# A change to a kernel

A Trainium2 kernel in Tile for eight cores. Each change is traced through the code before it is run; then its result is given, and at the end why.

## The inputs

From the reference program:

~~~python
D_MODEL = 1024
BATCH = 1
SEQ = 512
DEPTH = 1
CHUNK = 64
Q_BLOCK = 64
ROPE_THETA = 500000.0
EPS = 1e-6
A_HEADS = 8
A_HEAD_DIM = 64
A_WIDTH = A_HEADS * A_HEAD_DIM
IDX_HEADS = 16
IDX_DIM = 64
TOPK_MAX = 256
B_HEADS = 4
B_HEAD_DIM = 128
B_WIDTH = B_HEADS * B_HEAD_DIM
CONV_WIDTH = 4
IN_SIZES = (
    A_WIDTH, A_WIDTH, A_WIDTH, A_WIDTH,
    IDX_HEADS * IDX_DIM, IDX_DIM, IDX_HEADS,
    B_WIDTH, B_WIDTH, B_WIDTH, B_WIDTH, B_WIDTH,
    B_HEADS, B_HEADS,
    D_MODEL, D_MODEL,
)
N_IN = sum(IN_SIZES)
kernel_name = 'hybrid_dsa_mlstm_gated_merge'
_drawn_inputs = setup_float32
def setup_float32(seed: int = 0) -> dict:
    key = jax.random.key(0)
    ks = jax.random.split(key, 12)
    f32 = jnp.float32
    x = jax.random.normal(ks[0], (BATCH, SEQ, D_MODEL), f32)
    norm_g = 1.0 + 0.05 * jax.random.normal(ks[1], (DEPTH, D_MODEL), f32)
    w_in = jax.random.normal(ks[2], (DEPTH, D_MODEL, N_IN), f32) * D_MODEL ** -0.5
    conv_w = jax.random.normal(ks[3], (DEPTH, CONV_WIDTH, 2 * B_WIDTH), f32) * CONV_WIDTH ** -0.5
    conv_b = 0.02 * jax.random.normal(ks[4], (DEPTH, 2 * B_WIDTH), f32)
    b_igate = 0.1 * jax.random.normal(ks[5], (DEPTH, B_HEADS), f32)
    b_fgate = 3.0 + 3.0 * jax.random.uniform(ks[6], (DEPTH, B_HEADS), f32)
    head_norm_g = 1.0 + 0.05 * jax.random.normal(ks[7], (DEPTH, B_WIDTH), f32)
    w_branch_a = jax.random.normal(ks[8], (DEPTH, A_WIDTH, D_MODEL), f32) * A_WIDTH ** -0.5
    w_branch_b = jax.random.normal(ks[9], (DEPTH, B_WIDTH, D_MODEL), f32) * B_WIDTH ** -0.5
    w_out = jax.random.normal(ks[10], (DEPTH, D_MODEL, D_MODEL), f32) * D_MODEL ** -0.5
    final_norm_g = 1.0 + 0.05 * jax.random.normal(ks[11], (D_MODEL,), f32)
    return {'x': x, 'norm_g': norm_g, 'w_in': w_in, 'conv_w': conv_w, 'conv_b': conv_b,
            'b_igate': b_igate, 'b_fgate': b_fgate, 'head_norm_g': head_norm_g,
            'w_branch_a': w_branch_a, 'w_branch_b': w_branch_b, 'w_out': w_out,
            'final_norm_g': final_norm_g}
def setup_float32(seed=0):
    import zlib
    import numpy as np
    out = dict(_drawn_inputs(seed))
    spreads = {}
    factors = {'conv_b': 8.0, 'b_igate': 8.0, 'head_norm_g': 3.752}
    for name, (base, spread) in spreads.items():
        noise = np.random.default_rng([zlib.crc32(name.encode()), seed]).standard_normal(out[name].shape)
        drawn = base * np.exp(spread * noise) if base else spread * noise
        out[name] = __import__('jax').numpy.asarray(drawn.astype(out[name].dtype))
    for name, factor in factors.items():
        out[name] = (out[name] * factor).astype(out[name].dtype)
    return out
def setup_inputs():
    return {k: jnp.asarray(v).astype(jnp.bfloat16) for k, v in setup_float32(0).items()}
~~~

## The kernel

This version passes the check below. Parts that the changes do not touch are left out, as marked.

~~~python
import numpy as np
import ml_dtypes
import concourse.bass as bass
import concourse.tile as tile
from concourse import mybir
BF = mybir.dt.bfloat16
F32 = mybir.dt.float32
ACT = mybir.ActivationFunctionType
OP = mybir.AluOpType
AX = mybir.AxisListType
GROUPS = [list(range(8))]
BIG = 1e30
NIT = 9
SPAN_LO, SPAN = 2.65, 4.4
O_AQ, O_AK, O_AV, O_AZ = 0, 512, 1024, 1536
O_IQ, O_IK, O_IW = 2048, 3072, 3136
O_BQ, O_BK, O_BV, O_BZ, O_BO = 3152, 3664, 4176, 4688, 5200
O_BI, O_GA, O_GB = 5712, 5720, 6744
NCF = 8 + 3 * NIT
def input_shard_spec():
    return {}
def _consts():
# ... lines 23 to 30 left out
    rot = np.zeros((128, 128), np.float32)
# ... lines 32 to 44 left out
    adm = np.zeros((8, 512), np.float32)
    cm = np.zeros((8, 128, 256), np.float32)
    cf = np.zeros((8, 128, NCF), np.float32)
    s = np.arange(512)
    for S in range(8):
        adm[S] = np.where(s < 64 * (S + 1), 0.0, -BIG)
        t = 64 * S + np.arange(64)
        for st in range(4):
            ss = st * 128 + np.arange(128)
# ... lines 54 to 57 left out
        st = SPAN * 3.0 ** -(np.arange(NIT) + 1.0)
        cf[S, :, 3:5] = (384.5, 256.5)
        cf[S, :, 5:7] = (st[0] - SPAN_LO, 2 * st[0] - SPAN_LO)
        cf[S, :, 7:7 + NIT] = st
        dl = np.append(st[1:] - st[:-1], -st[-1])
        cf[S, :, NCF - 1] = 0.125 if S < 4 else 1.0
        cf[S, :, 7 + NIT:NCF - 1] = np.stack([dl, 2 * dl], 1).reshape(-1)
    c["adm"] = adm.astype(bf)
    c["cm"] = cm.reshape(1024, 256).astype(bf)
    c["cf"] = cf.reshape(1024, NCF)
    sel = np.zeros((96, 256), np.float32)
    for b in (0, 32, 64):
        sel[b:b + 4] = np.repeat(np.eye(4, dtype=np.float32)[:, :, None], 64, 2).reshape(4, 256)
    c["sel"] = sel
    return c
def kernel(tc, ins, outs):
    nc = tc.nc
    x, w_in = ins["x"], ins["w_in"]
    out = outs[0]
    cst = {k: nc.inline_tensor(v, name="cst_" + k) for k, v in _consts().items()}
    pid = nc.partition_id()
    with tc.sbuf_pool(name="per", bufs=1) as per, tc.sbuf_pool(name="wk", bufs=2) as wk, \
            tc.psum_pool(name="ps", bufs=8) as psp, tc.manual_schedule():
        def pp(shape, dt=F32):
            return psp.tile(shape, dt, name="pp", tag="pp", bufs=4)
        def pq(shape, dt=F32):
            return psp.tile(shape, dt, name="pq", tag="pq", bufs=3)
        def p1(shape, dt=F32):
            return psp.tile(shape, dt, name="p1", tag="p1", bufs=1)
        def T(shape, dt, name, tag=None):
            return per.tile(shape, dt, name=name, tag=tag or name)
        V, S, G, PE = nc.vector, nc.scalar, nc.gpsimd, nc.tensor
        def dep(inst, on):
            if on is not None:
                tc.add_manual_dep(inst.ins, on.ins.name,
                                  mybir.DependencyInfo(mybir.DependencyClass.Sync, mybir.DependencyReason.DATA), reason="after exchange")
            return inst
        def load(dst, src, eng=None, on=None):
            return dep((eng or nc.sync).dma_start(out=dst, in_=src), on)
        wv = w_in[0].rearrange("(k p) c -> p k c", p=128)
        def wload(dst, off, n, own=True, on=None):
            load(dst, wv[:, :, bass.ds(pid * n + off, n)] if own else wv[:, :, off:off + n], on=on)
        identt = T([128, 128], BF, "identt")
        S.dma_start(out=identt[:], in_=cst["ident"][:, :])
        grow = T([8, 128], BF, "grow")
        S.dma_start(out=grow[:], in_=ins["norm_g"][0, :].rearrange("(k p) -> k p", p=128))
        S.preload_act_table_set("natural_log_exp_and_others")
        ident = identt[:]
        mats = T([128, 384], BF, "mats")
        rot, emat, trib = mats[:, 0:128], mats[:, 128:256], mats[:, 256:384]
# ... lines 108 to 110 left out
        pwm = p1([128, 512])
        for _ in range(5):
            PE.matmul(pwm[:], warm[:, 0:128], warm[:], start=True, stop=True)
        bdq = T([128, 8, 2, 64], BF, "bdq")
        G.memset(bdq[:], 0.0)
        rowsm = T([8, 128], BF, "rowsm")
        G.memset(rowsm[:], 2.0)
        half = T([128, 1], F32, "half")
        G.memset(half[:], 0.5)
        u = T([128, 515], BF, "u")
        G.memset(u[:, 0:3], 0.0)
        AFT = T([128, 4, 3, 32], F32, "AFT")
        G.memset(AFT[:], 0.0)
        pre = T([128, 4, 4], F32, "pre")
        G.memset(pre[:], 0.0)
        bda = T([128, 4, 2, 64], BF, "bda")
        G.memset(bda[:], 0.0)
        xt = [T([128, 1024], BF, f"xt{k}") for k in range(4)]
        for k in range(4):
            load(xt[k][:], x[0, k * 128:(k + 1) * 128, :])
        w_iq = T([128, 8, 128], BF, "w_iq")
        wload(w_iq[:], O_IQ, 128)
        load(mats[:], cst["mats"][:, :])
        w_ik = T([128, 8, 2, 64], BF, "w_ik")
        wload(w_ik[:, :, 0, :], O_IK, 64, own=False)
        cs = T([128, 2, 512], BF, "cs")
        load(cs[:], cst["cs"][:, :, :])
        w_iw = T([128, 8, 16], BF, "w_iw")
        wload(w_iw[:], O_IW, 16, own=False)
        w_bif = T([128, 8, 8], BF, "w_bif")
        wload(w_bif[:], O_BI, 8, own=False)
        cf = T([128, NCF], F32, "cf")
# ... lines 143 to 150 stand in the diff
        V.memset(ones_b[:], 1.0)
        mean_b = T([128, 128], BF, "mean_b")
        V.memset(mean_b[:], 1.0 / 128)
        epsb = T([128, 2], F32, "epsb")
        V.memset(epsb[:, 0:1], 1e-6)
        V.memset(epsb[:, 1:2], 4e-6)
        LN = T([96, 128], F32, "LN")
        V.memset(LN[:], 0.0)
        V.memset(LN[32:36, :], -1.0)
        V.memset(LN[64:68, :], -1.0)
        lnsc = T([128, 1], F32, "lnsc")
        V.memset(lnsc[:], float(np.log(128.0 ** -0.5 / 4)))
        gf = T([128, 8], F32, "gf")
        pg = pq([128, 8], BF)
        PE.transpose(pg[:], grow[:], ident[0:8, 0:8])
        V.tensor_copy(out=gf[:], in_=pg[:])
        xg = T([128, 8, 512], BF, "xg")
        ss = T([128, 4], F32, "ss")
        sqj = T([128, 1024], BF, "sqj")
        for k in range(4):
            S.activation(sqj[:], xt[k][:], ACT.Square, accum_out=ss[:, k:k + 1])
# ... lines 172 to 178 stand in the diff
                if hf == 0 or kt < 4:
                    V.tensor_scalar(out=d_, in0=s_, scalar1=gf[:, kt:kt + 1], scalar2=None, op0=OP.mult)
                else:
                    S.activation(d_, s_, ACT.Copy, scale=gf[:, kt:kt + 1])
        def proj(p, w, src, c0=0, n=512, ks=range(8)):
            for kt in ks:
                PE.matmul(p, w(kt), src[:, kt, c0:c0 + n], start=kt == 0, stop=kt == 7)
        def flat(w):
            return lambda kt: w[:, kt].rearrange("p a d -> p (a d)")
        qi = T([128, 512], BF, "qi")
        wq_ = lambda kt: w_iq[:, kt, :]
        piq = [pq([128, 256]) for _ in range(2)]
# ... lines 191 to 215 stand in the diff
        identf = T([128, 128], F32, "identf")
        trif = T([128, 128], F32, "trif")
# ... lines 218 to 224 stand in the diff
            V.tensor_tensor(out=rt[h][1][:], in0=prr[h][:], in1=cs[:, 1, c], op=OP.mult)
            V.tensor_tensor(out=qi[:, c], in0=rt[h][0][:], in1=rt[h][1][:], op=OP.add)
        with tc.collective(replica_groups=GROUPS, shared_outs=[bdq[:]], sems=1, stream="i") as cc:
            (s0,) = cc.sems
            n = 0
            for h in range(2):
                n += cc.remote_dma_broadcast_einops(bdq[64 * h:64 * h + 64, :, h, :], qi[64 * h:64 * h + 64, :], remote_sem=s0,
                                                    rearrange="R p (S t) -> S p R t")
            cc.wait_inc(s0, n, acquire=[bdq[:]])
            e1 = cc.last_trigger
        rbc = T([128, 512], BF, "rbc")
        S.copy(rbc[:], prb[:])
        rawk = T([128, 512], BF, "rawk")
        S.copy(rawk[:], pik[:])
        piw = pq([128, 8, 2])
        for kt in range(8):
            PE.matmul(piw[:].rearrange("p a b -> p (a b)"), xo2[:, kt].rearrange("p a t -> p (a t)"), w_iw[:, kt, :], start=kt == 0, stop=kt == 7)
        prk = pp([128, 512])
        PE.matmul(prk[:], rot, rawk[:], start=True, stop=True)
        pg8 = pq([128, 4, 8])
# ... lines 245 to 252 stand in the diff
        rk = [T([128, 512], BF, f"rk{a}") for a in range(2)]
# ... lines 254 to 263 stand in the diff
        V.tensor_scalar(out=wd[:, 0, :], in0=emat, scalar1=wsel[:, 0:1], scalar2=None, op0=OP.mult)
        V.tensor_tensor(out=gT[:], in0=gT[:], in1=gbias[:].unsqueeze(1).broadcast_to([128, 4, 8]), op=OP.add)
        for a in range(1, 8):
            if a % 2:
# ... lines 268 to 307 stand in the diff
            PE.matmul(prs[r][:], bdq[:, r].rearrange("p h t -> p (h t)"), ki[:], start=True, stop=True)
            rls[r] = wk.tile([128, 512], BF, name="rl", bufs=4)
            if r in (1, 2, 4, 5, 7):
                S.activation(rls[r][:], prs[r][:], ACT.Relu)
            else:
# ... lines 313 to 343 stand in the diff
        hmul(7)
        sc_back(4)
        sc_front(7)
        for r in (5, 6, 7):
            sc_back(r)
        S.preload_act_table_set("exp_and_others")
# ... lines 350 to 355 stand in the diff
        V.bn_aggr(out=mv[:], in_=st6[:])
        sd = T([128, 1], F32, "sd")
        G.tensor_tensor(out=sd[:], in0=mv[:, 1:2], in1=half[:], op=OP.pow)
        scm = T([128, 512], F32, "scm")
        V.tensor_tensor(out=scm[:], in0=psc[:], in1=admb[:], op=OP.add)
# ... lines 361 to 375 stand in the diff
        va_all = T([128, 8, 4, 64], BF, "va_all")
        qkb = T([128, 512], BF, "qkb")
        pcb = T([128, 512], F32, "pcb")
        th = T([128, 512], F32, "th")
        qkb_all = T([128, 8, 512], BF, "qkb_all")
        vb_all = T([128, 8, 4, 64], BF, "vb_all")
        zz = T([128, 512], BF, "zz")
# ... lines 383 to 510 stand in the diff
        for it in range(NIT):
# ... lines 512 to 517 stand in the diff
                V.tensor_tensor(out=T12c[:], in0=T12c[:], in1=cf[:, 2:3].broadcast_to([128, 2]), op=OP.add)
            if it in fill_v:
                fill_v[it]()
            if it in fill_a:
                fill_a[it]()
            nb = wk.tile([128, 1], F32, name="nb")
            V.scalar_tensor_tensor(out=j2[:], in0=cnt[:], scalar=1.0, in1=cf[:, 3:5], op0=OP.mult, op1=OP.is_le, accum_out=nb[:])
            T12 = wk.tile([128, 2], F32, name="T12")
# ... lines 526 to 563 stand in the diff
                S.copy(PTs[j][:], ppts[j][:])
            else:
                V.tensor_copy(out=PTs[j][:], in_=ppts[j][:])
        def pvm(j):
            for h in range(2):
# ... lines 569 to 632 stand in the diff
        pya = pp([128, 8, 64])
# ... lines 634 to 644 stand in the diff
        mga = T([128, 8, 64], F32, "mga", tag="xt2")
        mgb = T([128, 8, 64], F32, "mgb", tag="xt3")
        mg = T([128, 8, 64], BF, "mg")
        for m in range(8):
            for k in range(4):
                PE.matmul(pyb[m // 4][:, m % 4, :], wb[:, k, m * 128:(m + 1) * 128], hb[:, k, :], start=k == 0, stop=k == 3)
        V.tensor_tensor(out=mga[:].rearrange("p m t -> p (m t)"), in0=pya[:].rearrange("p m t -> p (m t)"), in1=sga[:], op=OP.mult)
        for hf in range(2):
            q = slice(4 * hf, 4 * hf + 4)
            c = slice(256 * hf, 256 * hf + 256)
            V.tensor_tensor(out=mgb[:, q].rearrange("p m t -> p (m t)"), in0=pyb[hf][:].rearrange("p m t -> p (m t)"), in1=sgb[:, c], op=OP.mult)
            V.tensor_tensor(out=mg[:, q], in0=mga[:, q], in1=mgb[:, q], op=OP.add)
        for k in range(8):
            for nh in range(2):
                PE.matmul(pf[64 * nh:64 * nh + 64, :], mg[:, k, :], wo[:, k, nh * 512:(nh + 1) * 512], start=False, stop=k == 7)
        junk2 = T([128, 512], BF, "junk2", tag="rk0")
        fs = T([128, 1], F32, "fs")
        S.activation(junk2[:], pf[:], ACT.Square, accum_out=fs[:])
        pfs = pq([128, 1])
        PE.matmul(pfs[:], ematf[:], fs[:], start=True, stop=True)
        fr = T([128, 1], F32, "fr")
        S.activation(fr[:], pfs[:], ACT.Ln, scale=1.0 / 1024, bias=epsb[:, 0:1])
        S.activation(fr[:], fr[:], ACT.Exp, scale=-0.5)
        fo = T([128, 512], BF, "fo")
        V.scalar_tensor_tensor(out=fo[:], in0=pf[:], scalar=fr[:], in1=fng[:], op0=OP.mult, op1=OP.mult)
        fo_all = T([128, 8, 512], BF, "fo_all", tag="hT")
        with tc.collective(replica_groups=GROUPS, shared_outs=[fo_all[:]], sems=1, stream="i") as cc:
            (s0,) = cc.sems
            n = cc.remote_dma_broadcast_einops(fo_all[:], fo[:], remote_sem=s0, repeat="R p c -> S p R c")
            cc.wait_inc(s0, n, acquire=[fo_all[:]])
        for nh in range(2):
            (nc.sync if nh else nc.scalar).dma_start(out=out[0].rearrange("(r t) d -> t r d", r=8)[:, :, nh * 512:(nh + 1) * 512], in_=fo_all[64 * nh:64 * nh + 64])
~~~

## The check

Each version is built for the chip and then run in the instruction-level simulator with its race detector on. The run must end, and the outputs must be finite and agree with the reference within bounds. A version can fail by a data race, a semaphore race, a deadlock, NaN or inf, wrong values, a read of memory that it has not written, or a refusal by the build. The simulator fills memory that was never written with NaN and refuses most reads of bytes that still belong to an earlier tile. Tile gives a tile its slot at its first write; tiles of one tag take their slots in the order in which the code first writes them, while other ready work may be reordered; a deadlock over slots is found when the kernel is built. The race detector takes semaphore waits and drains, with what follows from them, as order. Queue order serves between TensorE's matmuls and transposes, except in the row-tile case below; on another engine it does not order a compute instruction's write after an earlier compute instruction's read, whatever the distance. It also counts as data races, when nothing orders them, two engines on one PSUM bank and 32-partition quadrant, reads included; two matmuls from different row tiles of one tiling mode into one bank and quadrant; and two Pool instructions in which different Q7 cores both read or both write the same 16 partitions, the cores being counted from each operand's start partition. A wait on an engine's compute instruction covers its earlier compute instructions. Most reads of SBUF or PSUM bytes last written under another tensor's name are refused, padding included.

## Change 1, to the kernel above

~~~diff
--- before.py
+++ after.py
@@ -143,8 +143,11 @@
         load(cf[:], cst["cf"][bass.ds(pid * 128, 128), :])
         load(gbias[:, 0:4], ins["b_igate"][0, :].unsqueeze(0).broadcast_to([128, 4]))
         load(gbias[:, 4:8], ins["b_fgate"][0, :].unsqueeze(0).broadcast_to([128, 4]))
-        w_qk = T([128, 8, 128], BF, "w_qk")
-        wload(w_qk[:], O_AQ, 128)
+        w_bqk = T([128, 8, 128], BF, "w_bqk")
+        wload(w_bqk[:], O_BQ, 128)
+        load(rowsm[0:4, :], ins["conv_w"][0][:, bass.ds(pid * 128, 128)])
+        load(rowsm[4:5, :], ins["conv_b"][:, bass.ds(pid * 128, 128)])
+        load(rowsm[5:6, 64:128], ins["head_norm_g"][:, bass.ds(pid * 64, 64)])
         ones_f = T([128, 128], F32, "ones_f")
         V.memset(ones_f[:], 1.0)
         ones_b = T([128, 128], BF, "ones_b")
@@ -172,7 +175,7 @@
         pts = [[pp([128, 4, 256], BF) for _ in range(2)] for _ in range(2)]
         for hf in range(2):
             for t2 in range(2):
-                for kt in range(8):
+                for kt in ((4, 5, 6, 7, 0, 1, 2, 3) if hf and t2 else range(8)):
                     PE.transpose(pts[hf][kt // 4][:, kt % 4, t2 * 128:(t2 + 1) * 128], xt[2 * hf + t2][:, kt * 128:(kt + 1) * 128], ident)
             for kt in range(8):
                 d_, s_ = xg[:, kt, hf * 256:hf * 256 + 256], pts[hf][kt // 4][:, kt % 4, :]
@@ -191,25 +194,25 @@
         prr = [pp([128, 256]) for _ in range(2)]
         raw = [T([128, 256], BF, f"raw{h}") for h in range(2)]
         rt = [[T([128, 256], BF, f"rt{h}{a}") for a in range(2)] for h in range(2)]
+        dg = T([128, 4, 128], BF, "dg")
         S.activation(ss[:], ss[:], ACT.Ln, scale=1.0 / 1024, bias=epsb[:, 0:1])
         S.activation(ss[:], ss[:], ACT.Exp, scale=-0.5)
+        for k in range(4):
+            V.tensor_scalar(out=dg[:, k], in0=ident, scalar1=ss[:, k:k + 1], scalar2=None, op0=OP.mult)
         proj(piq[0][:], wq_, xg, 0, 256)
         S.copy(raw[0][:], piq[0][:])
-        proj(piq[1][:], wq_, xg, 256, 256, range(4))
+        kperm = (4, 5, 0, 6, 1, 7, 2, 3)
+        for i, kt in enumerate(kperm):
+            PE.matmul(piq[1][:], wq_(kt), xg[:, kt, 256:512], start=i == 0, stop=i == 7)
         PE.matmul(prr[0][:], rot, raw[0][:], start=True, stop=True)
-        proj(piq[1][:], wq_, xg, 256, 256, range(4, 8))
         S.copy(raw[1][:], piq[1][:])
-        dg = T([128, 4, 128], BF, "dg")
-        for k in range(4):
-            V.tensor_scalar(out=dg[:, k], in0=ident, scalar1=ss[:, k:k + 1], scalar2=None, op0=OP.mult)
         G.tensor_copy(out=w_ik[:, :, 1, :], in_=w_ik[:, :, 0, :])
-        pik = pq([128, 512])
-        proj(pik[:], flat(w_ik), xg, ks=range(2))
         prb = pp([128, 512])
         PE.matmul(prb[:], ones_b[:], dg[:].rearrange("p a b -> p (a b)"), start=True, stop=True)
-        proj(pik[:], flat(w_ik), xg, ks=range(2, 4))
+        pik = pq([128, 512])
+        proj(pik[:], flat(w_ik), xg, ks=range(1))
         PE.matmul(prr[1][:], rot, raw[1][:], start=True, stop=True)
-        proj(pik[:], flat(w_ik), xg, ks=range(4, 8))
+        proj(pik[:], flat(w_ik), xg, ks=range(1, 8))
         xo2 = T([128, 8, 2, 64], BF, "xo2")
         for d in range(2):
             G.tensor_copy(out=xo2[:, :, d, :], in_=xg[:, :, bass.ds(pid * 64, 64)])
@@ -218,7 +221,6 @@
         ematf = T([128, 128], F32, "ematf")
         G.tensor_copy(out=identf[:], in_=ident)
         G.tensor_copy(out=trif[:], in_=trib)
-        G.tensor_copy(out=ematf[:], in_=emat)
         for h in range(2):
             c = slice(256 * h, 256 * h + 256)
             V.tensor_tensor(out=rt[h][0][:], in0=raw[h][:], in1=cs[:, 0, c], op=OP.mult)
@@ -245,8 +247,11 @@
         for st in range(4):
             for kt in range(8):
                 PE.matmul(pg8[:, st, :], xg[:, kt, st * 128:(st + 1) * 128], w_bif[:, kt, :], start=kt == 0, stop=kt == 7)
-        pqk = pq([128, 512])
-        proj(pqk[:], lambda kt: w_qk[:, kt, :], xg)
+        psm = p1([128, 8], BF)
+        PE.transpose(psm[:], rowsm[:], ident[0:8, 0:8])
+        pbqk = pq([128, 512])
+        wbq_ = lambda kt: w_bqk[:, kt, :]
+        proj(pbqk[:], wbq_, xg, ks=range(4))
         csr = T([128, 2, 512], BF, "csr")
         V.tensor_tensor(out=csr[:], in0=cs[:], in1=rbc[:].unsqueeze(1).broadcast_to([128, 2, 512]), op=OP.mult)
         ki = T([128, 512], BF, "ki")
@@ -254,10 +259,10 @@
         wsel = T([128, 8], F32, "wsel")
         wtmp = T([128, 8], F32, "wtmp")
         V.tensor_tensor(out=rk[0][:], in0=rawk[:], in1=csr[:, 0, :], op=OP.mult)
+        V.tensor_tensor(out=rk[1][:], in0=prk[:], in1=csr[:, 1, :], op=OP.mult)
+        V.tensor_tensor(out=ki[:], in0=rk[0][:], in1=rk[1][:], op=OP.add)
         V.tensor_scalar(out=wtmp[:], in0=piw[:, :, 1], scalar1=cf[:, 1:2], scalar2=None, op0=OP.mult)
         V.scalar_tensor_tensor(out=wsel[:], in0=piw[:, :, 0], scalar=cf[:, 0:1], in1=wtmp[:], op0=OP.mult, op1=OP.add)
-        V.tensor_tensor(out=rk[1][:], in0=prk[:], in1=csr[:, 1, :], op=OP.mult)
-        V.tensor_tensor(out=ki[:], in0=rk[0][:], in1=rk[1][:], op=OP.add)
         gT = T([128, 4, 8], F32, "gT")
         V.tensor_tensor(out=gT[:], in0=pg8[:], in1=ss[:].unsqueeze(2).broadcast_to([128, 4, 8]), op=OP.mult)
         wd = T([128, 8, 128], BF, "wd")
@@ -268,40 +273,46 @@
                 S.activation(wd[:, a, :], emat, ACT.Copy, scale=wsel[:, a:a + 1])
             else:
                 V.tensor_scalar(out=wd[:, a, :], in0=emat, scalar1=wsel[:, a:a + 1], scalar2=None, op0=OP.mult)
+        smf = T([128, 8], F32, "smf")
+        cbh = T([128, 2], F32, "cbh")
+        V.tensor_copy(out=smf[:], in_=psm[:])
+        V.tensor_scalar(out=cbh[:], in0=smf[:, 4:6], scalar1=0.5, scalar2=None, op0=OP.mult)
         fa = T([128, 4, 4], F32, "fa")
         S.activation(fa[:], gT[:, :, 4:8], ACT.Abs)
         S.activation(fa[:], fa[:], ACT.Exp, scale=-1.0)
         S.activation(fa[:], fa[:], ACT.Ln, bias=1.0)
         lfT = T([128, 4, 4], F32, "lfT")
         hT = T([128, 8, 512], BF, "hT")
-        for kt in range(5):
-            G.tensor_tensor(out=hT[:, kt, :], in0=xg[:, kt, :], in1=rbc[:], op=OP.mult)
-        w_v = T([128, 8, 2, 64], BF, "w_v")
-        w_bqk = T([128, 8, 128], BF, "w_bqk")
-        wload(w_bqk[:], O_BQ, 128, on=e1)
-        load(rowsm[0:4, :], ins["conv_w"][0][:, bass.ds(pid * 128, 128)])
-        load(rowsm[4:5, :], ins["conv_b"][:, bass.ds(pid * 128, 128)])
-        load(rowsm[5:6, 64:128], ins["head_norm_g"][:, bass.ds(pid * 64, 64)])
+        cdg = T([128, 4, 128], BF, "cdg")
+        for tap in range(4):
+            G.tensor_scalar(out=cdg[:, tap], in0=ident, scalar1=smf[:, tap:tap + 1], scalar2=None, op0=OP.mult)
+        w_qk = T([128, 8, 128], BF, "w_qk")
+        wload(w_qk[:], O_AQ, 128, on=e1)
+        admb = T([128, 512], BF, "admb")
+        load(admb[:], cst["adm"][bass.ds(pid, 1), :].broadcast_to([128, 512]))
         R = T([96, 256], F32, "R")
         load(R[:], cst["sel"][:, :])
-        admb = T([128, 512], BF, "admb")
-        load(admb[:], cst["adm"][bass.ds(pid, 1), :].broadcast_to([128, 512]))
         cm = T([128, 256], BF, "cm")
         load(cm[:], cst["cm"][bass.ds(pid * 128, 128), :])
+        w_v = T([128, 8, 2, 64], BF, "w_v")
         wload(w_v[:, :, 0, :], O_AV, 64)
         wload(w_v[:, :, 1, :], O_BV, 64)
+        w_bo = T([128, 8, 64], BF, "w_bo")
+        wload(w_bo[:], O_BO, 64)
         w_z = T([128, 8, 2, 64], BF, "w_z")
         wload(w_z[:, :, 0, :], O_AZ, 64)
         wload(w_z[:, :, 1, :], O_BZ, 64)
-        w_bo = T([128, 8, 64], BF, "w_bo")
-        wload(w_bo[:], O_BO, 64)
         w_ga = T([128, 8, 128], BF, "w_ga")
         wload(w_ga[:], O_GA, 128)
         w_gb = T([128, 8, 128], BF, "w_gb")
         wload(w_gb[:], O_GB, 128)
+        wa = T([128, 4, 1024], BF, "wa")
+        load(wa[:], ins["w_branch_a"][0].rearrange("(k p) c -> p k c", p=128))
         wb = T([128, 4, 1024], BF, "wb")
         wo = T([128, 8, 1024], BF, "wo")
         wov = ins["w_out"][0].rearrange("(k p) c -> p k c", p=128)
+        xr = T([128, 512], BF, "xr")
+        fng = T([128, 512], BF, "fng")
         prs, rls = {}, {}
         def sc_front(r):
             prs[r] = pp([128, 512])
@@ -313,31 +324,26 @@
                 V.tensor_scalar(out=rls[r][:], in0=prs[r][:], scalar1=0.0, scalar2=None, op0=OP.max)
         def sc_back(r):
             PE.matmul(psc[:], wd[:, r, :], rls[r][:], start=r == 0, stop=r == 7)
-        smf = T([128, 8], F32, "smf")
-        cbh = T([128, 2], F32, "cbh")
+        def hmul(kt, eng=None):
+            (eng or V).tensor_tensor(out=hT[:, kt, :], in0=xg[:, kt, :], in1=rbc[:], op=OP.mult)
         rawq = T([128, 512], BF, "rawq")
         rq = [T([128, 512], BF, f"rq{a}") for a in range(2)]
-        cdg = T([128, 4, 128], BF, "cdg")
         AFs = T([96, 512], F32, "AFs")
         M = T([96, 512], F32, "M")
-        def hmul(kt):
-            V.tensor_tensor(out=hT[:, kt, :], in0=xg[:, kt, :], in1=rbc[:], op=OP.mult)
         psc = pq([128, 512])
         sc_front(0)
         V.scalar_tensor_tensor(out=lfT[:], in0=gT[:, :, 4:8], scalar=0.0, in1=fa[:], op0=OP.min, op1=OP.subtract)
         sc_front(1)
         sc_front(2)
-        hmul(5)
-        S.activation(rawq[:], pqk[:], ACT.Copy, scale=cf[:, NCF - 1:NCF])
-        sc_back(0)
-        sc_front(3)
         V.tensor_copy(out=pre[:, 1], in_=lfT[:, 0])
         V.tensor_tensor(out=pre[:, 2], in0=lfT[:, 0], in1=lfT[:, 1], op=OP.add)
         V.tensor_tensor(out=pre[:, 3], in0=pre[:, 2], in1=lfT[:, 2], op=OP.add)
+        sc_back(0)
+        sc_front(3)
+        hmul(6)
         sc_back(1)
         sc_front(4)
         sc_back(2)
-        hmul(6)
         sc_front(5)
         sc_back(3)
         sc_front(6)
@@ -350,6 +356,7 @@
         pF = p1([128, 4, 4])
         PE.matmul(pF[:], trif[:], lfT[:], start=True, stop=False)
         PE.matmul(pF[:], ones_f[:], pre[:], start=False, stop=True)
+        proj(pbqk[:], wbq_, xg, ks=range(4, 8))
         st6 = T([128, 6], F32, "st6")
         V.bn_stats(out=st6[:], in_=psc[:])
         mv = T([128, 2], F32, "mv")
@@ -361,15 +368,10 @@
         V.tensor_copy(out=AFT[:, :, 2, 0:4], in_=pF[:])
         V.tensor_tensor(out=AFT[:, :, 0:2, 0:4], in0=gT[:, :, 0:4].unsqueeze(2).broadcast_to([128, 4, 2, 4]),
                         in1=AFT[:, :, 2:3, 0:4].broadcast_to([128, 4, 2, 4]), op=OP.subtract)
-        pes = []
-        lnr = [T([128, 4, 64], F32, f"pexp{st}") for st in range(4)]
-        def bexp(st):
-            pd = pp([128, 256])
-            PE.matmul(pd[:], AFs[0:64, st * 128:(st + 1) * 128], R[0:64, :], start=True, stop=False)
-            PE.matmul(pd[:], ident, cm[:, st * 64:st * 64 + 64].unsqueeze(1).broadcast_to([128, 4, 64]), start=False, stop=True)
-            pes.append(pd)
-        def bexp2(st):
-            S.activation(lnr[st][:].rearrange("p j t -> p (j t)"), pes[st][:], ACT.Exp, bias=lnsc[:])
+        for kt in range(6):
+            hmul(kt, G)
+        G.tensor_copy(out=ematf[:], in_=emat)
+        pexp = T([128, 4, 4, 64], F32, "pexp")
         qk = T([128, 512], BF, "qk")
         vv = T([128, 2, 4, 64], BF, "vv")
         qka_all = T([128, 8, 512], BF, "qka_all")
@@ -383,128 +385,133 @@
         bo = T([64, 512], BF, "bo")
         ga = T([128, 512], BF, "ga")
         gb = T([128, 512], BF, "gb")
-        wa = T([128, 4, 1024], BF, "wa")
         thz = T([128, 512], F32, "thz")
         azd = T([128, 8, 64], BF, "azd")
         bzd = T([128, 8, 64], BF, "bzd")
         bod = T([128, 8, 64], BF, "bod")
         ga_all = T([128, 8, 64], BF, "ga_all")
         gb_all = T([128, 8, 64], BF, "gb_all")
-        xr = T([128, 512], BF, "xr")
-        fng = T([128, 512], BF, "fng")
         X = {}
-        G.tensor_tensor(out=rq[0][:], in0=rawq[:], in1=csr[:, 0, :], op=OP.mult)
-        psm = pq([128, 8], BF)
-        PE.transpose(psm[:], rowsm[:], ident[0:8, 0:8])
-        prq = pp([128, 512])
-        PE.matmul(prq[:], rot, rawq[:], start=True, stop=True)
-        pbqk = pp([128, 512])
-        proj(pbqk[:], lambda kt: w_bqk[:, kt, :], hT)
+        def bexp(b):
+            pd = pp([128, 2, 256])
+            for i in range(2):
+                st = 2 * b + i
+                PE.matmul(pd[:, i, :], AFs[0:64, st * 128:(st + 1) * 128], R[0:64, :], start=True, stop=False)
+                PE.matmul(pd[:, i, :], ident, cm[:, st * 64:st * 64 + 64].unsqueeze(1).broadcast_to([128, 4, 64]), start=False, stop=True)
+            X["pd", b] = pd
+        def bexp2(b):
+            S.activation(pexp[:, 2 * b:2 * b + 2].rearrange("p s j t -> p (s j t)"), X["pd", b][:].rearrange("p s c -> p (s c)"), ACT.Exp, bias=lnsc[:])
         pAF = p1([96, 512])
         for st in range(4):
             PE.matmul(pAF[:, st * 128:(st + 1) * 128], AFT[:, st].rearrange("p a b -> p (a b)"), identf[:], start=True, stop=True)
+        pqk = pq([128, 512])
+        wqk_ = lambda kt: w_qk[:, kt, :]
+        proj(pqk[:], wqk_, xg, ks=range(4))
+        pc = pq([128, 512])
+        for tap in range(4):
+            PE.matmul(pc[:], cdg[:, tap], u[:, tap:tap + 512], start=tap == 0, stop=tap == 3)
+        proj(pqk[:], wqk_, xg, ks=range(4, 8))
         pv = pq([128, 4, 2, 64])
-        for st in range(4):
+        def pvp(st):
             for kt in range(8):
                 PE.matmul(pv[:, st].rearrange("p a d -> p (a d)"), xg[:, kt, st * 128:(st + 1) * 128], w_v[:, kt].rearrange("p a d -> p (a d)"), start=kt == 0, stop=kt == 7)
-        def v0():
-            V.tensor_copy(out=smf[:], in_=psm[:])
-            V.tensor_scalar(out=cbh[:], in0=smf[:, 4:6], scalar1=0.5, scalar2=None, op0=OP.mult)
-            V.tensor_tensor(out=rq[1][:], in0=prq[:], in1=csr[:, 1, :], op=OP.mult)
-            for tap in range(4):
-                G.tensor_scalar(out=cdg[:, tap], in0=ident, scalar1=smf[:, tap:tap + 1], scalar2=None, op0=OP.mult)
+        pvp(0)
+        pvp(1)
+        prq = pp([128, 512])
+        PE.matmul(prq[:], rot, rawq[:], start=True, stop=True)
+        pvp(2)
+        pvp(3)
+        bexp(0)
+        bexp(1)
+        pbo = pp([64, 512])
+        proj(pbo[:], lambda kt: w_bo[:, kt, :], hT)
+        sp = T([128, 4, 4, 64], BF, "sp")
+        psss = []
+        for b in range(2):
+            pss = pq([128, 2, 4, 64])
+            for i in range(2):
+                st = 2 * b + i
+                for j in range(4):
+                    PE.matmul(pss[:, i, j, :], qkb_all[:, 4 + j, st * 128:st * 128 + 128], qkb_all[:, j, bass.ds(pid * 64, 64)], start=True, stop=True)
+            psss.append(pss)
+        pls = []
+        for j in range(4):
+            pl = pp([128, 512])
+            PE.matmul(pl[:], bda[:, j].rearrange("p h t -> p (h t)"), qka_all[:, 4 + j, :], start=True, stop=False)
+            pls.append(pl)
+        def spm(b):
+            V.tensor_tensor(out=sp[:, 2 * b:2 * b + 2], in0=psss[b][:], in1=pexp[:, 2 * b:2 * b + 2], op=OP.mult)
         def a0():
             S.copy(AFs[:], pAF[:])
+        def v0():
+            V.tensor_tensor(out=u[:, 3:515], in0=pbqk[:], in1=rbc[:], op=OP.mult)
+        def a1():
+            S.activation(pcb[:], pc[:], ACT.Identity, bias=smf[:, 4:5])
         def v1():
+            V.tensor_tensor_scan(out=M[32:36, :], data0=AFs[32:36, :], data1=AFs[32:36, :], initial=0.0, op0=OP.max, op1=OP.max)
+            for b, src in ((32, M), (64, AFs)):
+                G.tensor_tensor(out=R[b:b + 4, :].rearrange("p (j t) -> p j t", j=4), in0=R[b:b + 4, :].rearrange("p (j t) -> p j t", j=4),
+                                in1=src[b:b + 4, bass.ds(pid * 64, 64)].unsqueeze(1).broadcast_to([4, 4, 64]), op=OP.mult)
+            G.memset(AFs[32:36, :], -1.0)
+        def a2():
+            S.activation(th[:], pcb[:], ACT.Tanh, scale=0.5)
+        def a3():
+            S.activation(rawq[:], pqk[:], ACT.Copy, scale=cf[:, NCF - 1:NCF])
+        def v3():
+            V.scalar_tensor_tensor(out=qkb[:], in0=th[:], scalar=1.0, in1=pcb[:], op0=OP.add, op1=OP.mult)
+            with tc.collective(replica_groups=GROUPS, shared_outs=[qkb_all[:]], sems=1, stream="i") as cc:
+                (s0,) = cc.sems
+                n = cc.remote_dma_broadcast_einops(qkb_all[:], qkb[:], remote_sem=s0, repeat="R p t -> S p R t")
+                cc.wait_inc(s0, n, acquire=[qkb_all[:]])
+                X["e3"] = cc.last_trigger
+        def v4():
+            V.tensor_tensor(out=rq[0][:], in0=rawq[:], in1=csr[:, 0, :], op=OP.mult)
+            V.tensor_tensor(out=rq[1][:], in0=prq[:], in1=csr[:, 1, :], op=OP.mult)
+        def v5():
             V.tensor_tensor(out=qk[:], in0=rq[0][:], in1=rq[1][:], op=OP.add)
             with tc.collective(replica_groups=GROUPS, shared_outs=[qka_all[:]], sems=1, stream="i") as cc:
                 (s0,) = cc.sems
                 n = cc.remote_dma_broadcast_einops(qka_all[:], qk[:], remote_sem=s0, repeat="R p t -> S p R t")
                 cc.wait_inc(s0, n, acquire=[qka_all[:]])
                 X["e2"] = cc.last_trigger
-        def a1():
-            S.copy(u[:, 3:515], pbqk[:])
-            X["pc"] = pp([128, 512])
-            for tap in range(4):
-                PE.matmul(X["pc"][:], cdg[:, tap], u[:, tap:tap + 512], start=tap == 0, stop=tap == 3)
-        def a2():
-            X["pz"] = pp([128, 512])
-            proj(X["pz"][:], flat(w_z), hT)
-        def v2():
-            V.tensor_tensor_scan(out=M[32:36, :], data0=AFs[32:36, :], data1=AFs[32:36, :], initial=0.0, op0=OP.max, op1=OP.max)
-            for b, src in ((32, M), (64, AFs)):
-                G.tensor_tensor(out=R[b:b + 4, :].rearrange("p (j t) -> p j t", j=4), in0=R[b:b + 4, :].rearrange("p (j t) -> p j t", j=4),
-                                in1=src[b:b + 4, bass.ds(pid * 64, 64)].unsqueeze(1).broadcast_to([4, 4, 64]), op=OP.mult)
-            G.memset(AFs[32:36, :], -1.0)
-        def v3():
+        def a5():
+            bexp2(0)
+        def a6():
+            bexp2(1)
+        def v6():
             V.tensor_tensor(out=vv[:].rearrange("p a s d -> p s a d"), in0=pv[:],
                             in1=ss[:].unsqueeze(2).unsqueeze(3).broadcast_to([128, 4, 2, 64]), op=OP.mult)
             with tc.collective(replica_groups=GROUPS, shared_outs=[va_all[:], vb_all[:]], sems=1, stream="i") as cc:
                 (s0,) = cc.sems
-                n = cc.remote_dma_broadcast_einops(va_all[:], vv[:, 0], remote_sem=s0, repeat="R p a t -> S p R a t")
-                n += cc.remote_dma_broadcast_einops(vb_all[:], vv[:, 1], remote_sem=s0, repeat="R p a t -> S p R a t")
+                n = cc.remote_dma_broadcast_einops(vb_all[:], vv[:, 1], remote_sem=s0, repeat="R p a t -> S p R a t")
+                n += cc.remote_dma_broadcast_einops(va_all[:], vv[:, 0], remote_sem=s0, repeat="R p a t -> S p R a t")
                 cc.wait_inc(s0, n, acquire=[va_all[:], vb_all[:]])
                 X["e2b"] = cc.last_trigger
-            for h in range(2):
-                q = slice(64 * h, 64 * h + 64)
-                G.tensor_copy(out=bda[q, :, h, :], in_=qka_all[q, 0:4, bass.ds(pid * 64, 64)])
-        def a3():
-            S.activation(pcb[:], X["pc"][:], ACT.Identity, bias=smf[:, 4:5])
-            X["pbo"] = pq([64, 512])
-            proj(X["pbo"][:], lambda kt: w_bo[:, kt, :], hT)
-        def a4():
-            S.activation(th[:], pcb[:], ACT.Tanh, scale=0.5)
-            X["pga"] = pp([128, 512])
-            proj(X["pga"][:], lambda kt: w_ga[:, kt, :], hT)
-        def v5():
-            V.scalar_tensor_tensor(out=qkb[:], in0=th[:], scalar=1.0, in1=pcb[:], op0=OP.add, op1=OP.mult)
-            with tc.collective(replica_groups=GROUPS, shared_outs=[qkb_all[:]], sems=1, stream="i") as cc:
-                (s0,) = cc.sems
-                n = cc.remote_dma_broadcast_einops(qkb_all[:], qkb[:], remote_sem=s0, repeat="R p t -> S p R t")
-                cc.wait_inc(s0, n, acquire=[qkb_all[:]])
-                X["e3"] = cc.last_trigger
-            load(wa[:], ins["w_branch_a"][0].rearrange("(k p) c -> p k c", p=128), on=X["e3"])
-        def a5():
-            S.activation(thz[:], X["pz"][:], ACT.Tanh, scale=0.5)
-            X["pgb"] = pp([128, 512])
-            proj(X["pgb"][:], lambda kt: w_gb[:, kt, :], hT)
-        def v6():
-            V.scalar_tensor_tensor(out=thz[:], in0=thz[:], scalar=1.0, in1=X["pz"][:], op0=OP.add, op1=OP.mult)
-            G.tensor_scalar(out=zz[:], in0=thz[:], scalar1=cbh[:, 1:2], scalar2=None, op0=OP.mult)
-        def a6():
-            S.activation(bo[:], X["pbo"][:], ACT.Tanh, scale=0.5)
-            bexp(0)
-            bexp(1)
-        def a7():
-            S.activation(ga[:], X["pga"][:], ACT.Tanh, scale=0.5)
-            bexp2(0)
-            bexp(2)
-            bexp(3)
-        def a8():
-            S.activation(gb[:], X["pgb"][:], ACT.Tanh, scale=0.5)
-            with tc.collective(replica_groups=GROUPS, shared_outs=[azd[:], bzd[:], bod[:], ga_all[:], gb_all[:]], sems=1, stream="i") as cc:
-                (s0,) = cc.sems
-                n = 0
-                for h in range(2):
-                    q = slice(64 * h, 64 * h + 64)
-                    for d_, s_ in ((bod, bo[:]), (bzd, zz[64:128, :]), (azd, zz[0:64, :])):
-                        n += cc.remote_dma_broadcast_einops(d_[q], s_, remote_sem=s0, rearrange="R p (S t) -> S p R t")
-                n += cc.remote_dma_broadcast_einops(gb_all[:], gb[:], remote_sem=s0, rearrange="R p (S t) -> S p R t")
-                n += cc.remote_dma_broadcast_einops(ga_all[:], ga[:], remote_sem=s0, rearrange="R p (S t) -> S p R t")
-                cc.wait_inc(s0, n, acquire=[azd[:], bzd[:], bod[:], ga_all[:], gb_all[:]])
-                X["e4"] = cc.last_trigger
-            load(wb[:], ins["w_branch_b"][0].rearrange("(k p) c -> p k c", p=128), on=X["e4"])
+            load(wb[:], ins["w_branch_b"][0].rearrange("(k p) c -> p k c", p=128), on=X["e2b"])
             load(wo[:, 0:4, :], wov[:, 0:4, :])
             load(wo[:, 4:8, :], wov[:, 4:8, :])
             for nh in range(2):
                 load(xr[64 * nh:64 * nh + 64, :], x[0, bass.ds(pid * 64, 64), nh * 512:nh * 512 + 512])
                 load(fng[64 * nh:64 * nh + 64, :], ins["final_norm_g"][nh * 512:nh * 512 + 512].unsqueeze(0).broadcast_to([64, 512]))
-        fill_a = {0: a0, 1: a1, 2: a2, 3: a3, 4: a4, 5: a5, 6: a6, 7: a7, 8: a8}
-        fill_v = {0: v0, 1: v1, 2: v2, 3: v3, 5: v5, 6: v6}
+            for h in range(2):
+                q = slice(64 * h, 64 * h + 64)
+                G.tensor_copy(out=bda[q, :, h, :], in_=qka_all[q, 0:4, bass.ds(pid * 64, 64)])
+        def a7():
+            S.activation(bo[:], pbo[:], ACT.Tanh, scale=0.5)
+            with tc.collective(replica_groups=GROUPS, shared_outs=[bod[:]], sems=1, stream="i") as cc:
+                (s0,) = cc.sems
+                n = 0
+                for h in range(2):
+                    n += cc.remote_dma_broadcast_einops(bod[64 * h:64 * h + 64], bo[:], remote_sem=s0, rearrange="R p (S t) -> S p R t")
+                cc.wait_inc(s0, n, acquire=[bod[:]])
+        def v8():
+            spm(0)
+            spm(1)
+        fill_a = {0: a0, 1: a1, 2: a2, 3: a3, 5: a5, 6: a6, 7: a7}
+        fill_v = {0: v0, 1: v1, 3: v3, 4: v4, 5: v5, 6: v6, 8: v8}
         T12 = wk.tile([128, 2], F32, name="T12")
         V.scalar_tensor_tensor(out=T12[:], in0=cf[:, 5:7], scalar=sd[:], in1=mv[:, 0:1].broadcast_to([128, 2]), op0=OP.mult, op1=OP.add)
         tab = T([128, 3 * NIT], F32, "tab")
-        V.tensor_scalar(out=tab[:], in0=cf[:, 7:NCF - 1], scalar1=sd[:], scalar2=None, op0=OP.mult)
         jv = T([128, 512], BF, "jv")
         ja = T([128, 512], BF, "ja")
         j2 = T([128, 2], F32, "j2")
@@ -512,6 +519,8 @@
             cnt = wk.tile([128, 2], F32, name="cnt")
             S.activation(ja[:], scm[:], ACT.Sign, scale=-1.0, bias=T12[:, 1:2], accum_out=cnt[:, 1:2])
             V.tensor_scalar(out=jv[:], in0=scm[:], scalar1=T12[:, 0:1], scalar2=None, op0=OP.is_lt, op1=OP.add, accum_out=cnt[:, 0:1])
+            if it == 0:
+                V.tensor_scalar(out=tab[:], in0=cf[:, 7:NCF - 1], scalar1=sd[:], scalar2=None, op0=OP.mult)
             T12c = wk.tile([128, 2], F32, name="T12c")
             V.tensor_tensor(out=T12c[:], in0=T12[:], in1=tab[:, NIT + 2 * it:NIT + 2 * it + 2], op=OP.add)
             if it == NIT - 1:
@@ -526,38 +535,31 @@
             V.scalar_tensor_tensor(out=T12[:], in0=nb[:].broadcast_to([128, 2]), scalar=tab[:, it:it + 1], in1=T12c[:], op0=OP.mult, op1=OP.add)
         mb = T([128, 512], BF, "mb")
         V.tensor_scalar(out=mb[:], in0=scm[:], scalar1=T12[:, 0:1], scalar2=-BIG, op0=OP.is_lt, op1=OP.mult)
-        for st in range(1, 4):
-            bexp2(st)
-        S.preload_act_table_set("natural_log_exp_and_others")
-        pls = []
-        for j in range(4):
-            pl = pp([128, 512])
-            PE.matmul(pl[:], bda[:, j].rearrange("p h t -> p (h t)"), qka_all[:, 4 + j, :], start=True, stop=False)
-            pls.append(pl)
-        sp = T([128, 4, 4, 64], BF, "sp")
-        def score_b(st):
-            pss = pq([128, 4, 64])
-            for j in range(4):
-                PE.matmul(pss[:, j, :], qkb_all[:, 4 + j, st * 128:st * 128 + 128], qkb_all[:, j, bass.ds(pid * 64, 64)], start=True, stop=True)
-            V.tensor_tensor(out=sp[:, st], in0=pss[:], in1=lnr[st][:], op=OP.mult)
+        pnm = pq([128, 256])
+        PE.matmul(pnm[:], LN[:], R[:], start=True, stop=True)
         for j in range(4):
             PE.matmul(pls[j][:], ident, mb[:], start=False, stop=True)
+        pden = pq([128, 256])
+        for st in range(4):
+            PE.matmul(pden[:], ones_b[:], sp[:, st].rearrange("p j t -> p (j t)"), start=st == 0, stop=st == 3)
         mx, sm, Ps = {}, {}, {}
         def vmax(j):
             mx[j] = wk.tile([128, 1], F32, name="mx", bufs=4)
             V.tensor_reduce(mx[j][:], pls[j][:], axis=AX.X, op=OP.max, negate=True)
+        def aexp(j):
             Ps[j] = wk.tile([128, 512], BF, name="P", bufs=4)
             sm[j] = wk.tile([128, 1], F32, name="sm", bufs=4)
             S.activation(Ps[j][:], pls[j][:], ACT.Exp, bias=mx[j][:], accum_out=sm[j][:])
         po = p1([128, 4, 64])
-        PTs, ppts = {}, {}
+        PTs, ppts, dgs = {}, {}, {}
+        def vdga(j):
+            V.reciprocal(sm[j][:], sm[j][:])
+            dgs[j] = wk.tile([128, 128], BF, name="dga", bufs=4)
+            V.tensor_scalar(out=dgs[j][:], in0=ident, scalar1=sm[j][:], scalar2=0.5, op0=OP.mult, op1=OP.mult)
         def trans(j):
-            V.reciprocal(sm[j][:], sm[j][:])
-            dga = wk.tile([128, 128], BF, name="dga", bufs=4)
-            V.tensor_scalar(out=dga[:], in0=ident, scalar1=sm[j][:], scalar2=0.5, op0=OP.mult, op1=OP.mult)
             ppts[j] = pp([128, 4, 128])
             for st in range(4):
-                PE.matmul(ppts[j][:, st, :], Ps[j][:, st * 128:(st + 1) * 128], dga[:], start=True, stop=True)
+                PE.matmul(ppts[j][:, st, :], Ps[j][:, st * 128:(st + 1) * 128], dgs[j][:], start=True, stop=True)
         def evac(j, eng):
             PTs[j] = wk.tile([128, 4, 128], BF, name="PT", bufs=4)
             if eng is S:
@@ -569,64 +571,89 @@
                 for st in range(4):
                     PE.matmul(po[64 * h:64 * h + 64, j, :], va_all[:, 2 * j + h, st, :], PTs[j][:, st, 64 * h:64 * h + 64], start=st == 0, stop=st == 3)
         vmax(0)
+        enm = T([128, 256], F32, "enm")
+        S.activation(enm[:], pnm[:], ACT.Exp)
+        aexp(0)
         vmax(1)
+        aexp(1)
+        rden = T([128, 256], F32, "rden")
+        V.tensor_tensor(out=rden[:], in0=pden[:], in1=enm[:], op=OP.abs_max)
+        vdga(0)
         trans(0)
         vmax(2)
-        score_b(0)
-        trans(1)
-        vmax(3)
-        score_b(1)
-        trans(2)
-        score_b(2)
-        score_b(3)
-        evac(0, S)
-        evac(1, V)
-        trans(3)
-        pden = pq([128, 256])
-        for st in range(4):
-            PE.matmul(pden[:], ones_b[:], sp[:, st].rearrange("p j t -> p (j t)"), start=st == 0, stop=st == 3)
-        rden = T([128, 256], F32, "rden")
-        S.activation(rden[:], pden[:], ACT.Abs)
-        pnm = pq([128, 256])
-        PE.matmul(pnm[:], LN[:], R[:], start=True, stop=True)
-        V.tensor_scalar(out=rden[:], in0=rden[:], scalar1=1.1e-19, scalar2=None, op0=OP.max)
-        S.activation(rden[:], rden[:], ACT.Ln)
-        pvm(0)
-        pvm(1)
+        aexp(2)
         pnum = pq([128, 4, 64])
         for j in range(4):
             for hf in range(2):
                 for st in range(4):
                     PE.matmul(pnum[64 * hf:64 * hf + 64, j, :], vb_all[:, 2 * j + hf, st, :], sp[:, st, j, :], start=st == 0, stop=st == 3)
-        evac(2, S)
-        V.tensor_tensor(out=rden[:], in0=rden[:], in1=pnm[:], op=OP.max)
-        S.activation(rden[:], rden[:], ACT.Exp, scale=-1.0)
-        evac(3, V)
-        pvm(2)
-        pvm(3)
+        vdga(1)
+        trans(1)
+        V.reciprocal(rden[:], rden[:])
+        vmax(3)
+        pz = pp([128, 512])
+        proj(pz[:], flat(w_z), hT, ks=range(4))
+        vdga(2)
+        trans(2)
+        aexp(3)
+        proj(pz[:], flat(w_z), hT, ks=range(4, 8))
+        evac(0, S)
         sgo = T([128, 4, 64], F32, "sgo")
         for h in range(2):
             q = slice(64 * h, 64 * h + 64)
             G.tensor_scalar(out=sgo[q], in0=bod[q, h::2, :], scalar1=1.0, scalar2=None, op0=OP.add)
-        sga = T([128, 512], F32, "sga", tag="xt0")
-        sgb = T([128, 512], F32, "sgb", tag="xt1")
-        G.tensor_scalar(out=sgb[:], in0=gb_all[:].rearrange("p r t -> p (r t)"), scalar1=1.0, scalar2=0.5, op0=OP.add, op1=OP.mult)
-        G.tensor_scalar(out=sga[:], in0=ga_all[:].rearrange("p r t -> p (r t)"), scalar1=1.0, scalar2=0.5, op0=OP.add, op1=OP.mult)
         V.tensor_tensor(out=rden[:], in0=rden[:], in1=sgo[:].rearrange("p j t -> p (j t)"), op=OP.mult)
         y = T([128, 256], BF, "y")
         V.tensor_tensor(out=y[:], in0=pnum[:].rearrange("p j t -> p (j t)"), in1=rden[:], op=OP.mult)
+        vdga(3)
+        trans(3)
         pmu = pq([128, 256])
         PE.matmul(pmu[:], mean_b[:], y[:], start=True, stop=True)
+        S.activation(thz[:], pz[:], ACT.Tanh, scale=0.5)
+        pvm(0)
+        pga = pp([128, 512])
+        proj(pga[:], lambda kt: w_ga[:, kt, :], hT)
+        evac(1, V)
         yc = T([128, 256], F32, "yc")
         V.tensor_tensor(out=yc[:], in0=y[:], in1=pmu[:], op=OP.subtract)
         yq = T([128, 256], BF, "yq")
         S.activation(yq[:], yc[:], ACT.Square)
+        V.scalar_tensor_tensor(out=thz[:], in0=thz[:], scalar=1.0, in1=pz[:], op0=OP.add, op1=OP.mult)
+        V.tensor_scalar(out=zz[:], in0=thz[:], scalar1=cbh[:, 1:2], scalar2=None, op0=OP.mult)
+        with tc.collective(replica_groups=GROUPS, shared_outs=[azd[:], bzd[:]], sems=1, stream="i") as cc:
+            (s0,) = cc.sems
+            n = 0
+            for h in range(2):
+                q = slice(64 * h, 64 * h + 64)
+                for d_, s_ in ((bzd, zz[64:128, :]), (azd, zz[0:64, :])):
+                    n += cc.remote_dma_broadcast_einops(d_[q], s_, remote_sem=s0, rearrange="R p (S t) -> S p R t")
+            cc.wait_inc(s0, n, acquire=[azd[:], bzd[:]])
+        evac(2, S)
+        evac(3, V)
         pvar = pq([128, 256])
         PE.matmul(pvar[:], mean_b[:], yq[:], start=True, stop=True)
+        pgb = pp([128, 512])
+        pvm(1)
+        S.activation(ga[:], pga[:], ACT.Tanh, scale=0.5)
+        proj(pgb[:], lambda kt: w_gb[:, kt, :], hT)
+        pvm(2)
+        pvm(3)
+        S.activation(gb[:], pgb[:], ACT.Tanh, scale=0.5)
+        S.preload_act_table_set("natural_log_exp_and_others")
+        with tc.collective(replica_groups=GROUPS, shared_outs=[ga_all[:], gb_all[:]], sems=1, stream="i") as cc:
+            (s0,) = cc.sems
+            n = cc.remote_dma_broadcast_einops(ga_all[:], ga[:], remote_sem=s0, rearrange="R p (S t) -> S p R t")
+            n += cc.remote_dma_broadcast_einops(gb_all[:], gb[:], remote_sem=s0, rearrange="R p (S t) -> S p R t")
+            cc.wait_inc(s0, n, acquire=[ga_all[:], gb_all[:]])
         rv = T([128, 256], F32, "rv")
         S.activation(rv[:], pvar[:], ACT.Ln, bias=epsb[:, 1:2])
         S.activation(rv[:], rv[:], ACT.Exp, scale=-0.5)
         oz = T([128, 4, 64], BF, "oz")
+        ycz = T([128, 4, 64], F32, "ycz")
+        hb = T([128, 4, 64], BF, "hb")
+        for h in range(2):
+            q = slice(64 * h, 64 * h + 64)
+            V.tensor_tensor(out=ycz[q], in0=yc[q].rearrange("p (j t) -> p j t", j=4), in1=bzd[q, h::2, :], op=OP.mult)
         for h in range(2):
             q = slice(64 * h, 64 * h + 64)
             V.tensor_tensor(out=oz[q], in0=po[q], in1=azd[q, h::2, :], op=OP.mult)
@@ -634,11 +661,11 @@
         for m in range(8):
             for k in range(4):
                 PE.matmul(pya[:, m, :], wa[:, k, m * 128:(m + 1) * 128], oz[:, k, :], start=k == 0, stop=k == 3)
-        V.tensor_tensor(out=yc[:], in0=yc[:], in1=rv[:], op=OP.mult)
-        hb = T([128, 4, 64], BF, "hb")
-        for h in range(2):
-            q = slice(64 * h, 64 * h + 64)
-            V.tensor_tensor(out=hb[q], in0=yc[q].rearrange("p (j t) -> p j t", j=4), in1=bzd[q, h::2, :], op=OP.mult)
+        V.tensor_tensor(out=hb[:].rearrange("p j t -> p (j t)"), in0=ycz[:].rearrange("p j t -> p (j t)"), in1=rv[:], op=OP.mult)
+        sga = T([128, 512], F32, "sga", tag="xt0")
+        sgb = T([128, 512], F32, "sgb", tag="xt1")
+        G.tensor_scalar(out=sga[:], in0=ga_all[:].rearrange("p r t -> p (r t)"), scalar1=1.0, scalar2=0.5, op0=OP.add, op1=OP.mult)
+        G.tensor_scalar(out=sgb[:], in0=gb_all[:].rearrange("p r t -> p (r t)"), scalar1=1.0, scalar2=0.5, op0=OP.add, op1=OP.mult)
         pyb = [pp([128, 4, 64]) for _ in range(2)]
         pf = p1([128, 512])
         PE.matmul(pf[:], ident, xr[:], start=True, stop=False)
~~~

### Trace

1. Hunks in order.
- w_bqk and the rowsm loads move to the front and w_qk moves later.
- The last transposes of `pts` run kt 4–7 first.
- `dg` moves earlier. `piq[1]` gets a permuted kt order. `prb` precedes `pik`. The `ematf` copy moves.
- `psm` goes to tag p1. `pbqk` (pq) replaces `pqk` and is projected from xg. The `ki` lines are reordered.
- `smf`, `cbh` and `cdg` move early; the weight loads are reordered.
- `hmul` gains an engine argument: kt 6 and 7 on Vector, 0–5 on Pool.
- The pbqk projection is finished after `pF`.
- `bexp` is regrouped into two tiles.
- Before the search loop stand `pAF`, `pqk`, `pc`, `pv`, `prq`, `bexp(0)`, `bexp(1)`, `pbo`, `pss` and `pls`.
- The fill functions a0–a7 and v0–v8 are redefined.
- `tab` moves into iteration 0.
- The tail is rewritten: `pnm`, `pden`, `vdga`, `pz`, `pga`, `pgb`, two collectives, `ycz`, `hb`.

2. Permuted orders. For `piq[1]`, `kperm = (4, 5, 0, 6, 1, 7, 2, 3)` names each of 0..7 once, with `start=i == 0` and `stop=i == 7`. The first matmul (kt 4) clears the has_written bits, a middle one (i=3, kt 6) adds, and the last (kt 3) stops. `prr[0]` now follows the group. The permuted transposes accumulate nothing, so their order is free. Closed.

3. Is `dg` ready before `prb`? `dg` reads `ss` after the Ln and Exp on Scalar, and the `prb` matmul follows all four `dg` writes in code. Closed.

4. `psm` on tag p1: it follows `pwm`, which nothing reads. `rowsm` is memset to 2.0 over all 8 rows, then loaded in rows 0–3, row 4 and half of row 5. `V.tensor_copy(out=smf[:], in_=psm[:])` precedes `cdg`, `cbh` and the next p1 tile, `pF`. Closed.

5. Scale of `u`. Before, `u` was the projection of hT = xg·rbc. Now `V.tensor_tensor(out=u[:, 3:515], in0=pbqk[:], in1=rbc[:], op=OP.mult)` multiplies after a projection of xg. rbc holds one value per column t, so the algebra agrees. `pbqk` starts at kt 0 and stops at kt 7, with other banks written in between. Closed.

6. hT coverage: `hmul(6)`, `hmul(7)` and the Pool loop `range(6)` cover all eight kt, all before `pbo`, the first reader. Closed.

7. Slots of pq (3): with `pbqk`, `psc` and `pqk` live, `pqk` takes the slot left by `pg8` after gT. `pc` can take psc's after bn_stats and the scm add. `pv` takes pbqk's, freed by v0. `pss` 0 and 1 need pqk's and pc's, freed in a3 and a1. pp (4): `prq`, two `pd` and `pbo` fill it; the four `pl` wait for v4, a5, a6 and a7. These releases are Vector and Scalar instructions, so TensorE alone waits. Counting slots alone gives no cycle.

8. Is the data written before those matmuls read it? The block stands at function level, ahead of the loop, and runs as Python meets it. First group: `PE.matmul(pc[:], cdg[:, tap], u[:, tap:tap + 512], ...)`. Earlier writes of `u`: only `G.memset(u[:, 0:3], 0.0)`. Columns 3..514 are written by v0, called by `fill_v[it]()` with it = 0, later in code. At tap 0 the read covers 0..511, at tap 3 it covers 3..514; the latter has no written column at all.

9. Could Tile still order v0 ahead of `pc`? Tile derives RAW, WAR and WAW from each tile's access history as instructions are traced. When `pc` is traced, the history of columns 3..514 is empty, so there is no RAW edge. When v0 is traced, the earlier read makes a WAR edge: v0 must wait for the `pc` matmuls. The dependency is therefore the reverse of the one intended. `dep(...)` is used only in `load`, and none stands here.

10. Is this one slip or the whole block? The same test on the rest:
- `PE.matmul(prq[:], rot, rawq[:], ...)` precedes a3 (it 3), the only writer of `rawq`.
- `bexp(0)` and `bexp(1)` read `AFs[0:64, ...]`, whose first write is `S.copy(AFs[:], pAF[:])` in a0. `R` is loaded, but its per-core product comes in v1, also later.
- `pss` reads `qkb_all`, filled by the collective of v3.
- `pls` reads `qka_all`, filled in v5, and `bda`, which is only the zero memset until v6.

The function definitions defer a0..v8; nothing defers these matmuls. In the old text `prq` followed the `rawq` copy, the conv matmuls sat inside a1 after the copy into `u`, and `bexp` sat inside a6 and a7. The change broke that order.

11. How does it show? `rawq`, `AFs`, `qkb_all` and `qka_all` have no write at all before their first read. Tile assigns a slot at the first write, so those reads concern tiles without one. A refusal or a reported cycle at the build is conceivable there, and the printed lines do not show the builder's message. `u` does hold a slot. If the build goes through, `pc` reads 512 columns of which at most three are written. The simulator fills never-written bytes with NaN and the check names such a read as a failure. The first meeting on the TensorE stream is `pc` at tap 0.

12. Remaining places, briefly.
- `pden` reads `sp` after v8; `enm` follows `pnm`; `LN` and `R` are written before it.
- `V.tensor_tensor(out=rden[:], in0=pden[:], in1=enm[:], op=OP.abs_max)` has one PSUM input, which the PSUM page of the Trainium skill allows (it permits VectorE at most one).
- `vdga(j)` follows `aexp(j)` for each j.
- `zz` is written before its collective; `gb_all` and `ga_all` are filled before `sgb` and `sga`.
- `fo_all` reuses hT's slot: a peer's `fo` needs this core's `gb`, which follows every read of hT by `pgb`. Closed.
- `tab` is written in iteration 0 before T12c reads it.

13. Weighing. The reads of step 10 hold on every schedule, since no edge puts the writes first and the WAR edges put them last. The earliest is the conv read of `u`, then `rawq` and `AFs`. The forecast is a read of memory never written. A build stop over tiles read before any write is the next most likely form, and a pass would need Tile to take a later write as the source of an earlier read.

Verdict before the run: it reads memory that it has not written, or goes out of bounds (chance of passing: 7 in 100).

### Result

The version read memory that it had not written, or went out of bounds.

~~~text
concourse.bass_interp.WorkerFailure: Worker process crashed during simulation: 1 (exit code 1), 2 (exit code 1), 3 (exit code 1), 4 (exit code 1), 5 (exit code 1), 6 (exit code 1), 7 (exit code 1)
Worker 1 raised RuntimeError: Attempt to read data for sbuf tensor u_133 (id: 14) accessed memory that's partially uninitialized
(The other workers' errors are in this exception's `raised`, and on stderr.)
~~~

## Why change 1 failed

Another version passed the same check. Against the failing version (the hunks that bear on the fault; 5 others are left out):

~~~diff
--- before.py
+++ after.py
@@ -408,41 +408,22 @@
         wqk_ = lambda kt: w_qk[:, kt, :]
         proj(pqk[:], wqk_, xg, ks=range(4))
         pc = pq([128, 512])
-        for tap in range(4):
-            PE.matmul(pc[:], cdg[:, tap], u[:, tap:tap + 512], start=tap == 0, stop=tap == 3)
-        proj(pqk[:], wqk_, xg, ks=range(4, 8))
         pv = pq([128, 4, 2, 64])
         def pvp(st):
             for kt in range(8):
                 PE.matmul(pv[:, st].rearrange("p a d -> p (a d)"), xg[:, kt, st * 128:(st + 1) * 128], w_v[:, kt].rearrange("p a d -> p (a d)"), start=kt == 0, stop=kt == 7)
-        pvp(0)
-        pvp(1)
-        prq = pp([128, 512])
-        PE.matmul(prq[:], rot, rawq[:], start=True, stop=True)
-        pvp(2)
-        pvp(3)
-        bexp(0)
-        bexp(1)
-        pbo = pp([64, 512])
-        proj(pbo[:], lambda kt: w_bo[:, kt, :], hT)
         sp = T([128, 4, 4, 64], BF, "sp")
         psss = []
-        for b in range(2):
-            pss = pq([128, 2, 4, 64])
-            for i in range(2):
-                st = 2 * b + i
-                for j in range(4):
-                    PE.matmul(pss[:, i, j, :], qkb_all[:, 4 + j, st * 128:st * 128 + 128], qkb_all[:, j, bass.ds(pid * 64, 64)], start=True, stop=True)
-            psss.append(pss)
         pls = []
-        for j in range(4):
-            pl = pp([128, 512])
-            PE.matmul(pl[:], bda[:, j].rearrange("p h t -> p (h t)"), qka_all[:, 4 + j, :], start=True, stop=False)
-            pls.append(pl)
         def spm(b):
             V.tensor_tensor(out=sp[:, 2 * b:2 * b + 2], in0=psss[b][:], in1=pexp[:, 2 * b:2 * b + 2], op=OP.mult)
         def a0():
             S.copy(AFs[:], pAF[:])
+            for tap in range(4):
+                PE.matmul(pc[:], cdg[:, tap], u[:, tap:tap + 512], start=tap == 0, stop=tap == 3)
+            proj(pqk[:], wqk_, xg, ks=range(4, 8))
+            pvp(0)
+            pvp(1)
         def v0():
             V.tensor_tensor(out=u[:, 3:515], in0=pbqk[:], in1=rbc[:], op=OP.mult)
         def a1():
~~~

The message names `u_133`, partially uninitialized. Before the loop stands `PE.matmul(pc[:], cdg[:, tap], u[:, tap:tap + 512], start=tap == 0, stop=tap == 3)`. The only earlier write to `u` is `G.memset(u[:, 0:3], 0.0)`, 3 of 515 columns. Columns 3..514 come from `V.tensor_tensor(out=u[:, 3:515], in0=pbqk[:], in1=rbc[:], op=OP.mult)` in v0, which runs only at `fill_v[it]()` with it = 0. Tile traces the read first, so it sees no write to wait for; v0 becomes a write after that read. Tap 0 reads columns 0..511, of which 509 are unwritten; which tap stopped the run is not printed, likely tap 0.

The rule, that a read of never-written bytes is refused, is the check's own and the message states it; the tracking of dependencies in traced order comes from Tile.

The repair moves the conv matmuls into a0. In iteration 0 `fill_v` is called before `fill_a`, so v0 is traced first and becomes their source. That cures it. The earlier kernel was protected the same way: its conv matmuls followed `S.copy(u[:, 3:515], pbqk[:])` in a1.

A chip would be harmed (not run): the convolution would take whatever SBUF held.

The trace in hindsight. The forecast was right, by the real cause. Steps 8 and 9 decided it. The result settles step 11's doubt whether the build goes through: it does, and the simulator stops at `u`.

Step 8 is true, also in "the latter has no written column at all": tap 3 reads exactly 3..514. Tap 0 has 3 written columns, tap 1 two, tap 2 one.

Step 10's further early reads (`rawq`, `AFs`, `qkb_all`, `qka_all`, `bda`) are not reached by the message; the printed hunk of the passing version takes those matmuls out of the block ahead of the loop, and where it puts them is not printed.

Step 12 checked `abs_max` only for its PSUM operand; the result does not reach that line. Step 11's build stop was a guess.

To carry over. When work moves out of deferred fill functions to a place ahead of the loop that calls them, check for each operand that its writer is traced earlier; Tile orders a read only after writes already traced.
